# A change to a kernel

A Trainium2 kernel in Tile for eight cores. Each change is traced through the code before it is run; then its result is given, and at the end why.

## The inputs

From the reference program:

~~~python
D_MODEL = 2048
BATCH = 1
SEQ = 256
DEPTH = 1
HEAD_DIM = 128
ATTN_Q_HEADS = 16
ATTN_KV_HEADS = 4
ATTN_GROUP = ATTN_Q_HEADS // ATTN_KV_HEADS
IDX_HEADS = 16
IDX_DIM = 64
TOPK_MAX = 256
Q_BLOCK = 128
RET_HEADS = 8
RET_QK_DIM = 128
RET_V_DIM = 256
RET_CHUNK = 128
ROPE_BASE = 10000.0
D_FF = 4 * D_MODEL
EPS = 1e-6
ATTN_W = ATTN_Q_HEADS * HEAD_DIM
KV_W = ATTN_KV_HEADS * HEAD_DIM
IDX_Q_W = IDX_HEADS * IDX_DIM
RET_QK_W = RET_HEADS * RET_QK_DIM
RET_V_W = RET_HEADS * RET_V_DIM
IN_SPLITS = (ATTN_W, KV_W, KV_W, IDX_Q_W, IDX_DIM, IDX_HEADS,
             RET_QK_W, RET_QK_W, RET_V_W, RET_V_W, D_MODEL, D_MODEL)
D_IN = ATTN_W + 2 * KV_W + IDX_Q_W + IDX_DIM + IDX_HEADS + 2 * RET_QK_W + 2 * RET_V_W + 2 * D_MODEL
kernel_name = "hybrid_dsa_retention_gated_block"
_drawn_inputs = setup_float32
def setup_float32(seed: int = 0) -> dict:
    key = jax.random.key(0)
    ks = jax.random.split(key, 14)
    def w(k, shape, fan_in):
        return jax.random.normal(k, shape, jnp.float32) * fan_in ** -0.5
    def gain(k, shape):
        return 1.0 + 0.02 * jax.random.normal(k, shape, jnp.float32)
    return {
        "x": jax.random.normal(ks[0], (BATCH, SEQ, D_MODEL), jnp.float32),
        "ln1_g": gain(ks[1], (DEPTH, D_MODEL)),
        "w_in": w(ks[2], (DEPTH, D_MODEL, D_IN), D_MODEL),
        "q_norm_g": gain(ks[3], (DEPTH, HEAD_DIM)),
        "k_norm_g": gain(ks[4], (DEPTH, HEAD_DIM)),
        "ret_gn_g": gain(ks[5], (DEPTH, RET_V_W)),
        "ret_gn_b": 0.02 * jax.random.normal(ks[6], (DEPTH, RET_V_W), jnp.float32),
        "w_up_attn": w(ks[7], (DEPTH, ATTN_W, D_MODEL), ATTN_W),
        "w_up_ret": w(ks[8], (DEPTH, RET_V_W, D_MODEL), RET_V_W),
        "w_out": w(ks[9], (DEPTH, D_MODEL, D_MODEL), D_MODEL),
        "ln2_g": gain(ks[10], (DEPTH, D_MODEL)),
        "w_ff1": w(ks[11], (DEPTH, D_MODEL, D_FF), D_MODEL),
        "w_ff2": w(ks[12], (DEPTH, D_FF, D_MODEL), D_FF),
    }
def setup_float32(seed=0):
    import zlib
    import numpy as np
    out = dict(_drawn_inputs(seed))
    spreads = {}
    factors = {'ln1_g': 2.672,
     'q_norm_g': 8.0,
     'k_norm_g': 8.0,
     'ret_gn_g': 8.0,
     'ret_gn_b': 8.0,
     'ln2_g': 9.87}
    for name, (base, spread) in spreads.items():
        noise = np.random.default_rng([zlib.crc32(name.encode()), seed]).standard_normal(out[name].shape)
        drawn = base * np.exp(spread * noise) if base else spread * noise
        out[name] = __import__('jax').numpy.asarray(drawn.astype(out[name].dtype))
    for name, factor in factors.items():
        out[name] = (out[name] * factor).astype(out[name].dtype)
    return out
def setup_inputs():
    return {k: jnp.asarray(v).astype(jnp.bfloat16) for k, v in setup_float32(0).items()}
~~~

## The kernel

This version passes the check below. Lines that stand in the diff are not repeated here, as marked.

~~~python
import numpy as np
from concourse import bass, mybir
BF = mybir.dt.bfloat16
F32 = mybir.dt.float32
ACTF = mybir.ActivationFunctionType
ALU = mybir.AluOpType
AX = mybir.AxisListType
G8 = [list(range(8))]
D = 2048
EPS = 1e-6
NEG = -1e30
O_AQ, O_AK, O_AV, O_IQ, O_IK, O_IW = 0, 2048, 2560, 3072, 4096, 4160
O_RQ, O_RK, O_RV, O_RG, O_GA, O_GB = 4176, 5200, 6224, 8272, 10320, 12368
SCALE = 128 ** -0.5
def input_shard_spec():
    return {}
def _tables():
    pos = np.arange(256, dtype=np.float64)
    inv = 10000.0 ** (-np.arange(0, 128, 2, dtype=np.float64) / 128)
    ang = pos[:, None] * inv[None]
    cs = np.stack([np.cos(ang), np.sin(ang)], 1)
    rot = np.zeros((8, 256, 2, 2, 64), np.float32)
    for h in range(8):
        lg = np.log(1.0 - 2.0 ** (-5.0 - h))
        gq = np.exp(lg * pos)
        gk = np.exp(-lg * pos) * SCALE
        rot[h, :, :, 0] = cs * gq[:, None, None]
        rot[h, :, :, 1] = cs * gk[:, None, None]
    s = np.arange(128)
    tri = (s[None, :] >= s[:, None]).astype(np.float32)
    con = np.concatenate([np.eye(128, dtype=np.float32), tri, np.ones((128, 128), np.float32), tri], 1)
    ca = np.zeros((8, 32, 256), np.float32)
    for c in range(8):
        for t in range(2):
            for i in range(16):
                ca[c, t * 16 + i] = np.where(np.arange(256) <= t * 128 + 16 * c + i, 0.0, NEG)
    return rot, con, ca
def kernel(tc, ins, outs):
    nc = tc.nc
    V, S, P, T, Y = nc.vector, nc.scalar, nc.gpsimd, nc.tensor, nc.sync
    rot_np, con_np, ca_np = _tables()
    rot_d = nc.inline_tensor(rot_np, name="rot_tab")
    con_d = nc.inline_tensor(con_np, name="con_tab")
    ca_d = nc.inline_tensor(ca_np, name="ca_tab")
    pid = nc.partition_id()
    c256 = pid * 256
# ... lines 47 to 52 stand in the diff
    w_o = ins["w_out"][0].rearrange("(k p) n -> p k n", p=128)
    w_1 = ins["w_ff1"][0].rearrange("(k p) n -> p k n", p=128)
# ... lines 55 to 70 stand in the diff
        e_a = ap.tile([128, 8, 2, 256], BF, name="e_a")
# ... lines 72 to 140 stand in the diff
                for t in range(2):
                    T.transpose(ptx[:, k4, t * 128:(t + 1) * 128], xt[:, t, k * 128:(k + 1) * 128], idb[:])
            for k4 in range(4):
# ... lines 144 to 180 stand in the diff
        for t in range(2):
            T.transpose(pti[:, t * 128:(t + 1) * 128], iqk[:, t, 0:128], idf)
# ... lines 183 to 188 stand in the diff
                pl = pa.tile([128, 512], F32, name="pl", tag="pa")
                T.matmul(pl[:, 0:n], iqT[h * 64:(h + 1) * 64, t * 128:(t + 1) * 128], ikT[h * 64:(h + 1) * 64, 0:n], start=True, stop=True)
                if h == 0:
                    ts(sc[:, t, 0:n], pl[:, 0:n], 0.0, iwt[:, t, 0:1], ALU.max, ALU.mult)
                else:
                    tmp = wk.tile([128, 256], F32, name="stmp", tag="f256", bufs=6)
                    ts(tmp[:, 0:n], pl[:, 0:n], 0.0, iwt[:, t, 1:2], ALU.max, ALU.mult)
                    V.tensor_tensor(sc[:, t, 0:n], sc[:, t, 0:n], tmp[:, 0:n], ALU.add)
# ... lines 197 to 212 stand in the diff
            xin = psr[t][:, 0:256].rearrange("p (q h d) -> p q h d", q=2, h=2)
            t1 = wk.tile([128, 2, 2, 64], F32, name="rt1", tag="f256", bufs=6)
            t2 = wk.tile([128, 2, 2, 64], F32, name="rt2", tag="f256", bufs=6)
            for h in range(2):
                V.scalar_tensor_tensor(t1[:, :, h], xin[:, :, h], r[:, t:t + 1], rot[:, t, 0], ALU.mult, ALU.mult)
                V.scalar_tensor_tensor(t2[:, :, h], xin[:, :, h], r[:, t:t + 1], rot[:, t, 1], ALU.mult, ALU.mult)
# ... lines 219 to 273 stand in the diff
        T.matmul(py[:, 1], inn[:, 256:384], rv[:, 1], start=False, stop=True)
        orb = cp.tile([128, 2, 256], BF, name="orb")
        for t in range(2):
            st = wk.tile([128, 6], F32, name="st", tag="st")
            V.bn_stats(st[:], py[:, t])
            mv = wk.tile([128, 2], F32, name="mv", tag="mv")
            V.bn_aggr(mv[:], st[:])
            rsd = wk.tile([128, 1], F32, name="rsd", tag="rsd")
            ts(mv[:, 1:2], mv[:, 1:2], EPS, 0.0, ALU.add, ALU.add)
            P.tensor_tensor(rsd[:], mv[:, 1:2], mh[:, 0:1], ALU.pow)
            yn = wk.tile([128, 256], F32, name="yn", tag="f256", bufs=6)
# ... lines 285 to 290 stand in the diff
                T.transpose(pto[:, f, t * 128:(t + 1) * 128], orb[:, t, f * 128:(f + 1) * 128], idb[:])
        orT = cp.tile([128, 2, 256], BF, name="orT")
        V.tensor_copy(orT[:], pto[:])
        send(e_r[:], orT[:], repeat="R p f t -> S p R f t")
        pta = pt.tile([128, 6, 128], BF, name="pta", tag="pt")
        for h in range(3):
            for t in range(2):
# ... lines 298 to 381 stand in the diff
            px = pm.tile([128, 2, 128], F32, name="px", tag="pm")
# ... lines 383 to 394 stand in the diff
                T.matmul(pss2[:, t:t + 1], x2q[:, ct, hs[t]], onesb[:], start=(ct == 0), stop=(ct == 1))
# ... lines 396 to 433 stand in the diff
                T.matmul(pz[:], e_h[t][:, k // 8, k % 8], w2[k // 16][:, k % 16], start=(k == 0), stop=(k == 63))
            ob = cp.tile([128, 256], BF, name=f"ob{t}")
            V.scalar_tensor_tensor(ob[:], pz[:], r2[:, t:t + 1], x2k[:, t], ALU.mult, ALU.add)
            send(e_o[t], ob[:], repeat="R p f -> S p R f")
            Y.dma_start(out_d[t * 128:(t + 1) * 128, :], e_o[t].rearrange("p r f -> p (r f)"))
        cc2_cm.__exit__(None, None, None)
~~~

## The check

Each version is built for the chip and then run in the instruction-level simulator with its race detector on. The run must end, and the outputs must be finite and agree with the reference within bounds. A version can fail by a data race, a semaphore race, a deadlock, NaN or inf, wrong values, a read of memory that it has not written, or a refusal by the build. The simulator fills memory that was never written with NaN and refuses most reads of bytes that still belong to an earlier tile. Tile gives a tile its slot at its first write; tiles of one tag take their slots in the order in which the code first writes them, while other ready work may be reordered; a deadlock over slots is found when the kernel is built. The race detector takes semaphore waits and drains, with what follows from them, as order. Queue order serves between TensorE's matmuls and transposes, except in the row-tile case below; on another engine it does not order a compute instruction's write after an earlier compute instruction's read, whatever the distance. It also counts as data races, when nothing orders them, two engines on one PSUM bank and 32-partition quadrant, reads included; two matmuls from different row tiles of one tiling mode into one bank and quadrant; and two Pool instructions in which different Q7 cores both read or both write the same 16 partitions, the cores being counted from each operand's start partition. A wait on an engine's compute instruction covers its earlier compute instructions. Most reads of SBUF or PSUM bytes last written under another tensor's name are refused, padding included.

## Change 1, to the kernel above

~~~diff
--- before.py
+++ after.py
@@ -47,6 +47,7 @@
     c128 = pid * 128
     kvo = (pid // 2) * 128
     x_d = ins["x"][0]
+    xv = x_d.rearrange("(t p) d -> p t d", p=128)
     w_in = ins["w_in"][0].rearrange("(k p) n -> p k n", p=128)
     w_ua = ins["w_up_attn"][0].rearrange("(k p) n -> p k n", p=128)
     w_ur = ins["w_up_ret"][0].rearrange("(k p) n -> p k n", p=128)
@@ -55,16 +56,26 @@
     w_2 = ins["w_ff2"][0].rearrange("(k p) n -> p k n", p=128)
     out_d = outs[0][0]
     ds = bass.ds
+    SYNC = mybir.DependencyInfo(mybir.DependencyClass.Sync, mybir.DependencyReason.DATA)
+    hist = []
+    def load(out, in_, lag=3, slow=False):
+        i = Y.dma_start(out, in_, allow_slow_non_contiguous=slow)
+        if len(hist) >= lag:
+            tc.add_manual_dep(i.ins, hist[-lag].ins.name, SYNC, reason="bounded loads in flight")
+        hist.append(i)
     def ts(out, in0, s1, s2, op0, op1):
         return V.tensor_scalar(out, in0, s1, s2, op0, op1)
+    def mul(out, in0, s1):
+        return V.tensor_scalar(out, in0, s1, 0.0, ALU.mult, ALU.add)
     with (
         tc.sbuf_pool(name="cst", bufs=1) as cp,
         tc.sbuf_pool(name="agb", bufs=1) as ap,
         tc.sbuf_pool(name="wk", bufs=2) as wk,
-        tc.sbuf_pool(name="w2", bufs=1) as wp2,
+        tc.sbuf_pool(name="wgt", bufs=1) as wp,
         tc.psum_pool(name="pm", bufs=4) as pm,
         tc.psum_pool(name="pt", bufs=2) as pt,
         tc.psum_pool(name="pa", bufs=2) as pa,
+        tc.manual_schedule(engines={mybir.EngineType.PE, mybir.EngineType.SP}),
     ):
         e_b = ap.tile([128, 2, 256], BF, name="e_b")
         e_r = ap.tile([128, 8, 2, 256], BF, name="e_r", tag="e_ro")
@@ -72,69 +83,77 @@
         e_m = [ap.tile([128, 8, 2, 128], BF, name=f"e_m{h}") for h in range(2)]
         e_x = [ap.tile([128, 8, 2, 128], BF, name=f"e_x{h}") for h in range(2)]
         e_s = ap.tile([128, 8, 2], F32, name="e_s")
-        rs_o = ap.tile([16, 2, 256], F32, name="rs_o")
+        rs_o = ap.tile([32, 256], F32, name="rs_o")
         sc = ap.tile([128, 2, 256], F32, name="sc")
-        lp = wp2
-        xt = lp.tile([128, 2, D], BF, name="xt", tag="sE")
-        xv = x_d.rearrange("(t p) d -> p t d", p=128)
-        con = cp.tile([128, 512], F32, name="con")
-        g1t = cp.tile([128, 16], BF, name="g1t")
-        for j in range(2):
-            Y.dma_start(xt[:, :, j * 1024:(j + 1) * 1024], xv[:, :, j * 1024:(j + 1) * 1024])
-        S.dma_start(con[:], con_d[:])
-        S.dma_start(g1t[:], ins["ln1_g"][0].rearrange("(k p) -> p k", p=128), allow_slow_non_contiguous=True)
-        wi = lp.tile([128, 16, 194], BF, name="wi")
-        Y.dma_start(wi[:, :, 0:128], w_in[:, :, ds(O_IQ + c128, 128)])
-        Y.dma_start(wi[:, :, 128:192], w_in[:, :, O_IK:O_IK + 64])
-        Y.dma_start(wi[:, :, 192:194], w_in[:, :, ds(O_IW + pid * 2, 2)], allow_slow_non_contiguous=True)
-        wr = lp.tile([128, 16, 512], BF, name="wr", tag="sA")
-        Y.dma_start(wr[:, :, 0:128], w_in[:, :, ds(O_RQ + c128, 128)])
-        Y.dma_start(wr[:, :, 128:256], w_in[:, :, ds(O_RK + c128, 128)])
-        Y.dma_start(wr[:, :, 256:512], w_in[:, :, ds(O_RV + c256, 256)])
-        rot = cp.tile([128, 2, 2, 2, 64], F32, name="rot", tag="c4")
-        for t in range(2):
-            S.dma_start(rot[:, t], rot_d[ds(pid, 1), t * 128:(t + 1) * 128].rearrange("o p a b d -> p (o a) b d"))
-        wa = lp.tile([128, 16, 512], BF, name="wa", tag="sB")
-        Y.dma_start(wa[:, :, 0:256], w_in[:, :, ds(O_AQ + c256, 256)])
-        Y.dma_start(wa[:, :, 256:384], w_in[:, :, ds(O_AK + kvo, 128)])
-        Y.dma_start(wa[:, :, 384:512], w_in[:, :, ds(O_AV + kvo, 128)])
-        wg = lp.tile([128, 16, 256], BF, name="wg", tag="sD")
-        Y.dma_start(wg[:], w_in[:, :, ds(O_RG + c256, 256)])
-        qkg = cp.tile([128, 2, 128], BF, name="qkg")
-        S.dma_start(qkg[:, 0], ins["q_norm_g"][0].partition_broadcast(128))
-        S.dma_start(qkg[:, 1], ins["k_norm_g"][0].partition_broadcast(128))
-        gn = cp.tile([128, 2, 256], BF, name="gn")
-        S.dma_start(gn[:, 0], ins["ret_gn_g"][0][ds(c256, 256)].partition_broadcast(128))
-        S.dma_start(gn[:, 1], ins["ret_gn_b"][0][ds(c256, 256)].partition_broadcast(128))
-        wab = lp.tile([128, 16, 2, 256], BF, name="wab", tag="sC")
-        Y.dma_start(wab[:, :, 0], w_in[:, :, ds(O_GA + c256, 256)])
-        Y.dma_start(wab[:, :, 1], w_in[:, :, ds(O_GB + c256, 256)])
-        xo = cp.tile([128, 2, 256], BF, name="xo", tag="c1a")
-        S.dma_start(xo[:], x_d[:, ds(c256, 256)].rearrange("(t p) d -> p t d", p=128))
-        g2t = cp.tile([128, 2], BF, name="g2t")
-        S.dma_start(g2t[:], ins["ln2_g"][0][ds(c256, 256)].rearrange("(k p) -> p k", p=128), allow_slow_non_contiguous=True)
-        wur = wp2.tile([128, 16, 256], BF, name="wur", tag="sU")
-        Y.dma_start(wur[:], w_ur[:, :, ds(c256, 256)])
-        wua = wp2.tile([128, 16, 256], BF, name="wua", tag="sV")
-        Y.dma_start(wua[:], w_ua[:, :, ds(c256, 256)])
-        wo = wp2.tile([128, 16, 256], BF, name="wo")
-        Y.dma_start(wo[:], w_o[:, :, ds(c256, 256)])
-        idf = con[:, 0:128]
-        m3 = con[:, 128:512]
         idb = cp.tile([128, 128], BF, name="idb")
-        V.tensor_copy(idb[:], idf)
+        P.memset(idb[:], 0.0)
+        P.affine_select(out=idb[:], in_=idb[:], compare_op=ALU.not_equal, fill=1.0, base=0, pattern=[[-1, 128]], channel_multiplier=1)
         ones = cp.tile([128, 128], F32, name="ones")
         V.memset(ones[:], 1.0)
         onesb = cp.tile([128, 1], BF, name="onesb")
         V.memset(onesb[:], 1.0)
         mh = cp.tile([128, 3], F32, name="mh")
         V.memset(mh[:], -0.5)
+        g1r = cp.tile([16, 128], BF, name="g1r")
+        S.dma_start(g1r[:], ins["ln1_g"][0].rearrange("(k p) -> k p", p=128))
+        xt = wp.tile([128, 2, D], BF, name="xt", tag="sE")
+        wg = wp.tile([128, 16, 256], BF, name="wg", tag="sD")
+        for j in range(4):
+            load(xt[:, :, j * 512:(j + 1) * 512], xv[:, :, j * 512:(j + 1) * 512], lag=6)
+            load(wg[:, j * 4:(j + 1) * 4], w_in[:, j * 4:(j + 1) * 4, ds(O_RG + c256, 256)], lag=6)
+        wi = wp.tile([128, 16, 194], BF, name="wi")
+        load(wi[:, :, 192:194], w_in[:, :, ds(O_IW + pid * 2, 2)], slow=True, lag=5)
+        for j in range(2):
+            ks = slice(j * 8, j * 8 + 8)
+            load(wi[:, ks, 0:128], w_in[:, ks, ds(O_IQ + c128, 128)], lag=4)
+            load(wi[:, ks, 128:192], w_in[:, ks, O_IK:O_IK + 64], lag=4)
+        con = cp.tile([128, 512], F32, name="con")
+        load(con[:], con_d[:])
+        wr = wp.tile([128, 16, 512], BF, name="wr", tag="sA")
+        rot = cp.tile([128, 2, 2, 2, 64], F32, name="rot", tag="c4")
+        for j in range(2):
+            ks = slice(j * 8, j * 8 + 8)
+            load(wr[:, ks, 0:128], w_in[:, ks, ds(O_RQ + c128, 128)])
+            load(wr[:, ks, 128:256], w_in[:, ks, ds(O_RK + c128, 128)])
+            load(wr[:, ks, 256:512], w_in[:, ks, ds(O_RV + c256, 256)])
+            load(rot[:, j], rot_d[ds(pid, 1), j * 128:(j + 1) * 128].rearrange("o p a b d -> p (o a) b d"))
+        ca = cp.tile([32, 256], F32, name="ca")
+        load(ca[:], ca_d[ds(pid, 1)].rearrange("o p s -> (o p) s"))
+        wa = wp.tile([128, 16, 512], BF, name="wa", tag="sB")
+        qkg = cp.tile([128, 2, 128], BF, name="qkg")
+        gn = cp.tile([128, 2, 256], BF, name="gn")
+        for j in range(2):
+            ks = slice(j * 8, j * 8 + 8)
+            load(wa[:, ks, 0:256], w_in[:, ks, ds(O_AQ + c256, 256)])
+            load(wa[:, ks, 256:384], w_in[:, ks, ds(O_AK + kvo, 128)])
+            load(wa[:, ks, 384:512], w_in[:, ks, ds(O_AV + kvo, 128)])
+            load(qkg[:, j], ins["q_norm_g" if j == 0 else "k_norm_g"][0].partition_broadcast(128))
+            load(gn[:, j], ins["ret_gn_g" if j == 0 else "ret_gn_b"][0][ds(c256, 256)].partition_broadcast(128))
+        wab = wp.tile([128, 16, 2, 256], BF, name="wab", tag="sC")
+        for g, o in enumerate((O_GA, O_GB)):
+            for j in range(2):
+                ks = slice(j * 8, j * 8 + 8)
+                load(wab[:, ks, g], w_in[:, ks, ds(o + c256, 256)])
+        xo = cp.tile([128, 2, 256], BF, name="xo", tag="c1a")
+        load(xo[:], x_d[:, ds(c256, 256)].rearrange("(t p) d -> p t d", p=128))
+        g2t = cp.tile([128, 2], BF, name="g2t")
+        load(g2t[:], ins["ln2_g"][0][ds(c256, 256)].rearrange("(k p) -> p k", p=128), slow=True)
+        wur = wp.tile([128, 16, 256], BF, name="wur", tag="sU")
+        wua = wp.tile([128, 16, 256], BF, name="wua", tag="sV")
+        wo = wp.tile([128, 16, 256], BF, name="wo")
+        for w, d in ((wur, w_ur), (wua, w_ua), (wo, w_o)):
+            for j in range(2):
+                ks = slice(j * 8, j * 8 + 8)
+                load(w[:, ks], d[:, ks, ds(c256, 256)])
         g1f = cp.tile([128, 16], F32, name="g1f")
-        V.tensor_copy(g1f[:], g1t[:])
         V.memset(sc[:], 0.0)
-        hhl = lp.tile([128, 2, 16, 256], BF, name="hhl", tag="sH")
+        V.memset(rs_o[:], 0.0)
+        hhl = wp.tile([128, 2, 16, 256], BF, name="hhl", tag="sH")
         hh, hl = hhl[:, 0], hhl[:, 1]
-        for kq in range(4):
+        ptg = pa.tile([128, 16], BF, name="ptg", tag="pa")
+        T.transpose(ptg[:], g1r[:], idb[0:16, 0:16])
+        V.tensor_copy(g1f[:], ptg[:])
+        def trans_x(kq):
             ptx = pt.tile([128, 4, 256], BF, name="ptx", tag="pt")
             for k4 in range(4):
                 k = kq * 4 + k4
@@ -144,37 +163,65 @@
                 k = kq * 4 + k4
                 S.activation(hh[:, k], ptx[:, k4], ACTF.Copy, scale=g1f[:, k:k + 1])
                 V.scalar_tensor_tensor(hl[:, k], ptx[:, k4], g1f[:, k:k + 1], hh[:, k], ALU.mult, ALU.subtract)
+        class Proj:
+            def __init__(self, w, n, lo=False):
+                self.ps = [pm.tile([128, 512], F32, name="ps", tag="pm") for _ in range(2)]
+                self.w, self.n = w, n
+                self.todo = []
+                if lo:
+                    for j in range(2):
+                        self.todo += [(hh, k) for k in range(j * 8, j * 8 + 8)] + [(hl, k) for k in range(j * 8, j * 8 + 8)]
+                else:
+                    self.todo = [(hh, k) for k in range(16)]
+                self.i = 0
+            def run(self, cnt):
+                for _ in range(cnt):
+                    src, k = self.todo[self.i]
+                    for t in range(2):
+                        T.matmul(self.ps[t][:, 0:self.n], src[:, k, t * 128:(t + 1) * 128], self.w[:, k, 0:self.n],
+                                 start=(self.i == 0), stop=(self.i == len(self.todo) - 1))
+                    self.i += 1
+        g3 = Proj(wg, 256)
+        trans_x(0)
+        trans_x(1)
+        g3.run(4)
+        trans_x(2)
+        g3.run(4)
+        trans_x(3)
+        g3.run(8)
         ms = cp.tile([128, 2], F32, name="ms")
         for t in range(2):
-            junk = wk.tile([128, D], mybir.dt.bfloat16, name="junk", tag="junk", bufs=1)
+            junk = wk.tile([128, D], BF, name="junk", tag="junk", bufs=1)
             S.activation(junk[:], xt[:, t], ACTF.Square, scale=float(D) ** -0.5, accum_out=ms[:, t:t + 1])
         r = cp.tile([128, 2], F32, name="r")
         ts(ms[:], ms[:], EPS, 0.0, ALU.add, ALU.add)
         P.tensor_tensor(r[:], ms[:], mh[:, 0:2], ALU.pow)
         rh = cp.tile([128, 2], F32, name="rh")
-        ts(rh[:], r[:], 0.5, 0.0, ALU.mult, ALU.add)
+        mul(rh[:], r[:], 0.5)
         rr = cp.tile([128, 2], F32, name="rr")
         V.tensor_tensor(rr[:], r[:], r[:], ALU.mult)
-        def proj(w, n, lo=False):
-            res = []
-            for t in range(2):
-                ps = pm.tile([128, 512], F32, name="ps", tag="pm")
-                res.append(ps)
-            nn = 32 if lo else 16
-            for i in range(nn):
-                k = i % 16
-                src = hh if i < 16 else hl
-                for t in range(2):
-                    T.matmul(res[t][:, 0:n], src[:, k, t * 128:(t + 1) * 128], w[:, k, 0:n], start=(i == 0), stop=(i == nn - 1))
-            return res
-        psi = proj(wi, 194, lo=True)
+        idf = con[:, 0:128]
+        m3 = con[:, 128:512]
+        g1 = Proj(wi, 194, lo=True)
+        g1.run(32)
+        psi = g1.ps
         iqk = cp.tile([128, 2, 256], F32, name="iqk", tag="c2a")
         iwt = cp.tile([128, 2, 2], F32, name="iwt")
         for t in range(2):
             S.activation(iqk[:, t, 0:128], psi[t][:, 0:128], ACTF.Copy)
-            ts(iqk[:, t, 128:192], psi[t][:, 128:192], r[:, t:t + 1], 0.0, ALU.mult, ALU.add)
-            ts(iqk[:, t, 192:256], psi[t][:, 128:192], r[:, t:t + 1], 0.0, ALU.mult, ALU.add)
+            S.activation(iqk[:, t, 128:192], psi[t][:, 128:192], ACTF.Copy, scale=r[:, t:t + 1])
+            mul(iqk[:, t, 192:256], psi[t][:, 128:192], r[:, t:t + 1])
             V.tensor_copy(iwt[:, t], psi[t][:, 192:194])
+        psg = g3.ps
+        sg = cp.tile([128, 2, 256], F32, name="sg", tag="c2d")
+        for t in range(2):
+            u = wk.tile([128, 256], F32, name="u", tag="f256", bufs=6)
+            v_ = wk.tile([128, 256], F32, name="v_", tag="f256", bufs=6)
+            S.activation(u[:], psg[t][:, 0:256], ACTF.Tanh, scale=rh[:, t:t + 1])
+            S.activation(v_[:], psg[t][:, 0:256], ACTF.Copy, scale=rh[:, t:t + 1])
+            V.scalar_tensor_tensor(sg[:, t], u[:], 1.0, v_[:], ALU.add, ALU.mult)
+        g2 = Proj(wr, 512)
+        g2.run(4)
         iqT = cp.tile([128, 256], F32, name="iqT", tag="c1b")
         ikT = cp.tile([128, 256], F32, name="ikT")
         pti = pt.tile([128, 512], F32, name="pti", tag="pt")
@@ -183,6 +230,7 @@
             T.transpose(pti[:, 256 + t * 128:256 + (t + 1) * 128], iqk[:, t, 128:256], idf)
         S.activation(iqT[:], pti[:, 0:256], ACTF.Copy)
         V.tensor_copy(ikT[:], pti[:, 256:512])
+        g2.run(2)
         for t in range(2):
             n = 128 * (t + 1)
             for h in range(2):
@@ -197,16 +245,18 @@
         cc_cm = tc.collective(
             replica_groups=G8,
             shared_outs=[rs_o[:], e_b[:], e_r[:], e_a[:], e_m[0][:], e_m[1][:], e_x[0][:], e_x[1][:], e_s[:]],
-            shared_ins=[sc[:]], sems=11)
+            shared_ins=[sc[:]], sems=12)
         cc = cc_cm.__enter__()
         sem_i = [0]
         def send(dst, src, **kw):
-            s = cc.sems[sem_i[0]]
+            sm_ = cc.sems[sem_i[0]]
             sem_i[0] += 1
-            n = cc.remote_dma_broadcast_einops(dst, src, remote_sem=s, **kw)
-            cc.wait_inc(s, n, acquire=[dst], acquire_for_writing=[src] if "reduce" in kw else [])
-        send(rs_o[:], sc[:], reduce="R (S i) t f -> S i t f", op=ALU.add)
-        psr = proj(wr, 512)
+            n = cc.remote_dma_broadcast_einops(dst, src, remote_sem=sm_, **kw)
+            cc.wait_inc(sm_, n, acquire=[dst], acquire_for_writing=[src] if "reduce" in kw else [])
+        send(rs_o[0:16, 0:128], sc[:, 0, 0:128], reduce="R (S i) f -> S i f", op=ALU.add)
+        send(rs_o[16:32, :], sc[:, 1], reduce="R (S i) f -> S i f", op=ALU.add)
+        g2.run(10)
+        psr = g2.ps
         rqk = cp.tile([128, 2, 2, 2, 64], BF, name="rqk")
         rv = cp.tile([128, 2, 256], BF, name="rv")
         for t in range(2):
@@ -219,55 +269,40 @@
             V.tensor_tensor(rqk[:, t, :, 0], t1[:, :, 0], t2[:, :, 1], ALU.subtract)
             V.tensor_tensor(rqk[:, t, :, 1], t1[:, :, 1], t2[:, :, 0], ALU.add)
             S.activation(rv[:, t], psr[t][:, 256:512], ACTF.Copy, scale=r[:, t:t + 1])
-        work = cp.tile([16, 2, 256], F32, name="work", tag="c2c")
-        bsel = cp.tile([16, 2, 256], BF, name="bsel")
-        for t in range(2):
-            n = 128 * (t + 1)
-            cat = wk.tile([16, 256], F32, name=f"cat{t}", tag="cat", bufs=2)
-            S.dma_start(cat[:], ca_d[ds(pid, 1), t * 16:(t + 1) * 16].rearrange("o p s -> (o p) s"))
-            V.tensor_tensor(work[:, t], rs_o[:, t], cat[:], ALU.add)
-            m8 = cp.tile([16, 8], F32, name=f"m8_{t}")
-            for _ in range(8):
-                V.max(m8[:], work[:, t, 0:n])
-                V.match_replace(work[:, t, 0:n], m8[:], work[:, t, 0:n], -3e38)
-            bt = wk.tile([16, 256], F32, name=f"bt{t}", tag="f256", bufs=6)
-            ts(bt[:], work[:, t], -2e38, NEG, ALU.is_gt, ALU.mult)
-            V.tensor_tensor(bsel[:, t], bt[:], cat[:], ALU.add)
-        send(e_b[:], bsel[:], repeat="R i t f -> S (R i) t f")
-        psa = proj(wa, 512)
-        aqk = cp.tile([128, 2, 3, 128], BF, name="aqk")
-        av = cp.tile([128, 2, 128], BF, name="av")
-        for t in range(2):
-            sq = wk.tile([128, 3, 128], F32, name="sq", tag="sq")
-            S.activation(sq[:], psa[t][:, 0:384].rearrange("p (h d) -> p h d", h=3), ACTF.Square, scale=128 ** -0.5)
-            s3 = wk.tile([128, 3], F32, name="s3", tag="s3")
-            V.reduce_sum(s3[:], sq[:], axis=AX.X)
-            rn = wk.tile([128, 3], F32, name="rn", tag="rn")
-            ts(rn[:], s3[:], rr[:, t:t + 1], EPS, ALU.mult, ALU.add)
-            P.tensor_tensor(rn[:], rn[:], mh[:], ALU.pow)
-            ts(rn[:], rn[:], r[:, t:t + 1], 0.0, ALU.mult, ALU.add)
-            for h in range(3):
-                V.scalar_tensor_tensor(aqk[:, t, h], psa[t][:, h * 128:(h + 1) * 128], rn[:, h:h + 1], qkg[:, h // 2], ALU.mult, ALU.mult)
-            S.activation(av[:, t], psa[t][:, 384:512], ACTF.Copy, scale=r[:, t:t + 1])
+        work = cp.tile([32, 256], F32, name="work", tag="c1c")
+        bsel = cp.tile([32, 256], BF, name="bsel")
+        V.tensor_tensor(work[:], rs_o[:], ca[:], ALU.add)
+        m8 = cp.tile([32, 8], F32, name="m8")
+        for _ in range(8):
+            V.max(m8[:], work[:])
+            V.match_replace(work[:], m8[:], work[:], -3e38)
+        bt = wk.tile([32, 256], F32, name="bt", tag="f256", bufs=6)
+        ts(bt[:], work[:], -2e38, NEG, ALU.is_gt, ALU.mult)
+        V.tensor_tensor(bsel[:], bt[:], ca[:], ALU.add)
+        send(e_b[:], bsel[:], repeat="R (t i) f -> S (R i) t f", sizes={"t": 2})
+        g4 = Proj(wa, 512)
+        g4.run(4)
         ptr = pt.tile([128, 4, 128], BF, name="ptr", tag="pt")
         for q in range(2):
             for t in range(2):
                 T.transpose(ptr[:, q * 2 + t], rqk[:, t, q].rearrange("p h d -> p (h d)"), idb[:])
         rT = cp.tile([128, 2, 256], BF, name="rT")
         S.activation(rT[:], ptr[:].rearrange("p (q t) d -> p q (t d)", q=2), ACTF.Copy)
+        g4.run(2)
+        ptx2 = pt.tile([128, 2, 256], BF, name="ptx2", tag="pt")
+        rbc = cp.tile([128, 256], F32, name="rbc", tag="c1b")
+        prb = pa.tile([128, 512], F32, name="prb", tag="pa")
+        for t in range(2):
+            dg = wk.tile([128, 128], F32, name="dg", tag="dg")
+            mul(dg[:], idf, rh[:, t:t + 1])
+            T.matmul(prb[:, t * 128:(t + 1) * 128], ones[:], dg[:], start=True, stop=True)
+        V.tensor_copy(rbc[:], prb[:, 0:256])
         pin = pa.tile([128, 512], F32, name="pin", tag="pa")
         T.matmul(pin[:, 0:256], rT[:, 1, 0:128], rT[:, 0, 0:256], start=True, stop=True)
         T.matmul(pin[:, 256:384], rT[:, 1, 128:256], rT[:, 0, 128:256], start=True, stop=True)
         inn = cp.tile([128, 384], BF, name="inn")
         V.tensor_tensor(inn[:], pin[:, 0:384], m3, ALU.mult)
-        psg = proj(wg, 256)
-        sg = cp.tile([128, 2, 256], F32, name="sg", tag="c2d")
-        for t in range(2):
-            u = wk.tile([128, 256], F32, name="u", tag="f256", bufs=6)
-            v_ = wk.tile([128, 256], F32, name="v_", tag="f256", bufs=6)
-            S.activation(u[:], psg[t][:, 0:256], ACTF.Tanh, scale=rh[:, t:t + 1])
-            S.activation(v_[:], psg[t][:, 0:256], ACTF.Copy, scale=rh[:, t:t + 1])
-            V.scalar_tensor_tensor(sg[:, t], u[:], 1.0, v_[:], ALU.add, ALU.mult)
+        g4.run(4)
         py = pa.tile([128, 2, 256], F32, name="py", tag="pa")
         T.matmul(py[:, 0], inn[:, 0:128], rv[:, 0], start=True, stop=True)
         T.matmul(py[:, 1], inn[:, 128:256], rv[:, 0], start=True, stop=False)
@@ -285,6 +320,31 @@
             V.scalar_tensor_tensor(yn[:], py[:, t], mv[:, 0:1], gn[:, 0], ALU.subtract, ALU.mult)
             V.scalar_tensor_tensor(yn[:], yn[:], rsd[:], gn[:, 1], ALU.mult, ALU.add)
             V.tensor_tensor(orb[:, t], yn[:], sg[:, t], ALU.mult)
+        g4.run(6)
+        psa = g4.ps
+        aqk = cp.tile([128, 2, 3, 128], BF, name="aqk")
+        av = cp.tile([128, 2, 128], BF, name="av")
+        for t in range(2):
+            sq = wk.tile([128, 3, 128], F32, name="sq", tag="sq", bufs=1)
+            S.activation(sq[:], psa[t][:, 0:384].rearrange("p (h d) -> p h d", h=3), ACTF.Square, scale=128 ** -0.5)
+            s3 = wk.tile([128, 3], F32, name="s3", tag="s3")
+            V.reduce_sum(s3[:], sq[:], axis=AX.X)
+            rn = wk.tile([128, 3], F32, name="rn", tag="rn")
+            ts(rn[:], s3[:], rr[:, t:t + 1], EPS, ALU.mult, ALU.add)
+            P.tensor_tensor(rn[:], rn[:], mh[:], ALU.pow)
+            mul(rn[:], rn[:], r[:, t:t + 1])
+            for h in range(3):
+                V.scalar_tensor_tensor(aqk[:, t, h], psa[t][:, h * 128:(h + 1) * 128], rn[:, h:h + 1], qkg[:, h // 2], ALU.mult, ALU.mult)
+            S.activation(av[:, t], psa[t][:, 384:512], ACTF.Copy, scale=r[:, t:t + 1])
+        ug = cp.tile([128, 2, 2, 256], F32, name="ug", tag="c4")
+        def gate(g, ct, pg):
+            for k in range(16):
+                T.matmul(pg[:, ct], wab[:, k, g, ct * 128:(ct + 1) * 128], hh[:, k], start=(k == 0), stop=(k == 15))
+            tg = wk.tile([128, 256], F32, name="tg", tag="f256", bufs=6)
+            V.tensor_tensor(tg[:], pg[:, ct], rbc[:], ALU.mult)
+            S.activation(ug[:, g, ct], tg[:], ACTF.Tanh)
+        pg0 = pm.tile([128, 2, 256], F32, name="pg", tag="pm")
+        gate(0, 0, pg0)
         pto = pt.tile([128, 2, 256], BF, name="pto", tag="pt")
         for f in range(2):
             for t in range(2):
@@ -298,84 +358,82 @@
                 T.transpose(pta[:, h * 2 + t], aqk[:, t, h], idb[:])
         aT = cp.tile([128, 3, 256], BF, name="aT")
         S.activation(aT[:], pta[:].rearrange("p (h t) d -> p h (t d)", h=3), ACTF.Copy)
+        gate(0, 1, pg0)
         pr = cp.tile([128, 2, 2, 256], BF, name="pr", tag="c2b")
-        for t in range(2):
+        def score(t, h):
             n = 128 * (t + 1)
-            for h in range(2):
-                pss = pa.tile([128, 512], F32, name="pss", tag="pa")
-                T.matmul(pss[:, 0:n], aT[:, h, t * 128:(t + 1) * 128], aT[:, 2, 0:n], start=True, stop=True)
-                sm = wk.tile([128, 256], F32, name="sm", tag="f256", bufs=6)
-                V.tensor_tensor(sm[:, 0:n], pss[:, 0:n], e_b[:, t, 0:n], ALU.add)
-                mx = wk.tile([128, 1], F32, name="mx", tag="mx")
-                V.reduce_max(mx[:], sm[:, 0:n], axis=AX.X)
-                nm = wk.tile([128, 1], F32, name="nm", tag="nm")
-                ts(nm[:], mx[:], -SCALE, 0.0, ALU.mult, ALU.add)
-                ls = wk.tile([128, 1], F32, name="ls", tag="ls")
-                pe = wk.tile([128, 256], F32, name="pe", tag="f256", bufs=6)
-                S.activation(pe[:, 0:n], sm[:, 0:n], ACTF.Exp, bias=nm[:], scale=SCALE, accum_out=ls[:])
-                rl = wk.tile([128, 1], F32, name="rl", tag="rl")
-                V.reciprocal(rl[:], ls[:])
-                ts(pr[:, h, t, 0:n], pe[:, 0:n], rl[:], 0.0, ALU.mult, ALU.add)
+            pss = pa.tile([128, 512], F32, name="pss", tag="pa")
+            T.matmul(pss[:, 0:n], aT[:, h, t * 128:(t + 1) * 128], aT[:, 2, 0:n], start=True, stop=True)
+            sm = wk.tile([128, 256], F32, name="sm", tag="f256", bufs=6)
+            V.tensor_tensor(sm[:, 0:n], pss[:, 0:n], e_b[:, t, 0:n], ALU.add)
+            mx = wk.tile([128, 1], F32, name="mx", tag="mx")
+            V.reduce_max(mx[:], sm[:, 0:n], axis=AX.X)
+            nm = wk.tile([128, 1], F32, name="nm", tag="nm")
+            mul(nm[:], mx[:], -SCALE)
+            ls = wk.tile([128, 1], F32, name="ls", tag="ls")
+            pe = wk.tile([128, 256], F32, name="pe", tag="f256", bufs=6)
+            S.activation(pe[:, 0:n], sm[:, 0:n], ACTF.Exp, bias=nm[:], scale=SCALE, accum_out=ls[:])
+            rl = wk.tile([128, 1], F32, name="rl", tag="rl")
+            V.reciprocal(rl[:], ls[:])
+            mul(pr[:, h, t, 0:n], pe[:, 0:n], rl[:])
+        pg1 = pm.tile([128, 2, 256], F32, name="pg", tag="pm")
+        for h in range(2):
+            for t in range(2):
+                score(t, h)
+        gate(1, 0, pg1)
         pTt = cp.tile([128, 2, 3, 128], BF, name="pTt")
         po = pa.tile([128, 2, 256], F32, name="po", tag="pa")
         oaT = cp.tile([128, 2, 256], BF, name="oaT")
-        for h in range(2):
+        def ptrans(h):
             ptp = pt.tile([128, 3, 128], BF, name="ptp", tag="pt")
             T.transpose(ptp[:, 0], pr[:, h, 0, 0:128], idb[:])
             T.transpose(ptp[:, 1], pr[:, h, 1, 0:128], idb[:])
             T.transpose(ptp[:, 2], pr[:, h, 1, 128:256], idb[:])
             S.activation(pTt[:, h], ptp[:], ACTF.Copy)
+        ptrans(0)
+        gate(1, 1, pg1)
+        ptrans(1)
+        for f in range(2):
+            for t in range(2):
+                T.transpose(ptx2[:, f, t * 128:(t + 1) * 128], xo[:, t, f * 128:(f + 1) * 128], idb[:])
+        for h in range(2):
             T.matmul(po[:, h, 0:128], av[:, 0], pTt[:, h, 0], start=True, stop=True)
             T.matmul(po[:, h, 128:256], av[:, 0], pTt[:, h, 1], start=True, stop=False)
             T.matmul(po[:, h, 128:256], av[:, 1], pTt[:, h, 2], start=False, stop=True)
         V.tensor_copy(oaT[:], po[:])
         send(e_a[:], oaT[:], repeat="R p f t -> S p R f t")
-        rbc = cp.tile([128, 256], F32, name="rbc", tag="c1b")
-        prb = pa.tile([128, 512], F32, name="prb", tag="pa")
-        for t in range(2):
-            dg = wk.tile([128, 128], F32, name="dg", tag="dg")
-            ts(dg[:], idf, rh[:, t:t + 1], 0.0, ALU.mult, ALU.add)
-            T.matmul(prb[:, t * 128:(t + 1) * 128], ones[:], dg[:], start=True, stop=True)
-        V.tensor_copy(rbc[:], prb[:, 0:256])
-        ug = cp.tile([128, 2, 2, 256], F32, name="ug", tag="c4")
-        for g in range(2):
-            pg = pm.tile([128, 2, 256], F32, name="pg", tag="pm")
-            for ct in range(2):
-                for k in range(16):
-                    T.matmul(pg[:, ct], wab[:, k, g, ct * 128:(ct + 1) * 128], hh[:, k], start=(k == 0), stop=(k == 15))
-                tg = wk.tile([128, 256], F32, name="tg", tag="f256", bufs=6)
-                V.tensor_tensor(tg[:], pg[:, ct], rbc[:], ALU.mult)
-                S.activation(ug[:, g, ct], tg[:], ACTF.Tanh)
-        ptx2 = pt.tile([128, 2, 256], BF, name="ptx2", tag="pt")
-        for f in range(2):
-            for t in range(2):
-                T.transpose(ptx2[:, f, t * 128:(t + 1) * 128], xo[:, t, f * 128:(f + 1) * 128], idb[:])
         xoT = cp.tile([128, 2, 256], F32, name="xoT")
         V.tensor_copy(xoT[:], ptx2[:])
         g2f = cp.tile([128, 2], F32, name="g2f")
         V.tensor_copy(g2f[:], g2t[:])
-        w1 = [wp2.tile([128, 16, 512], BF, name=f"w1_{j}", tag="s" + "AB"[j]) for j in range(2)]
+        g2h = cp.tile([128, 2], F32, name="g2h")
+        mul(g2h[:], g2f[:], 0.5)
+        xgT = cp.tile([128, 2, 256], F32, name="xgT")
+        for ct in range(2):
+            mul(xgT[:, ct], xoT[:, ct], g2f[:, ct:ct + 1])
+        w1 = [wp.tile([128, 16, 512], BF, name=f"w1_{j}", tag="s" + "AB"[j]) for j in range(2)]
         for j in range(2):
-            for q in range(2):
-                Y.dma_start(w1[j][:, q * 8:(q + 1) * 8], w_1[:, q * 8:(q + 1) * 8, ds(pid * 1024 + j * 512, 512)])
-        w2 = []
+            for q in range(4):
+                ks = slice(q * 4, q * 4 + 4)
+                load(w1[j][:, ks], w_1[:, ks, ds(pid * 1024 + j * 512, 512)])
         mT = [cp.tile([128, 2, 128], BF, name=f"mT{h}") for h in range(2)]
         hs = [slice(0, 128), slice(128, 256)]
+        pus = [pm.tile([128, 2, 2, 128], F32, name="pu", tag="pm") for _ in range(2)]
+        m1s = [wk.tile([128, 2, 128], F32, name="m1", tag="m1") for _ in range(2)]
+        def up(s, h):
+            w, e = ((wur, e_r), (wua, e_a))[s]
+            for ct in range(2):
+                for k in range(16):
+                    T.matmul(pus[h][:, s, ct], w[:, k, ct * 128:(ct + 1) * 128], e[:, k // 2, k % 2, hs[h]], start=(k == 0), stop=(k == 15))
         for h in range(2):
-            pu = pm.tile([128, 2, 2, 128], F32, name="pu", tag="pm")
-            for s, (w, e) in enumerate(((wur, e_r), (wua, e_a))):
-                for ct in range(2):
-                    for k in range(16):
-                        T.matmul(pu[:, s, ct], w[:, k, ct * 128:(ct + 1) * 128], e[:, k // 2, k % 2, hs[h]], start=(k == 0), stop=(k == 15))
-            m1 = wk.tile([128, 2, 128], F32, name="m1", tag="f256", bufs=6)
+            up(0, h)
+            V.scalar_tensor_tensor(m1s[h][:], ug[:, 1, :, hs[h]], 1.0, pus[h][:, 0], ALU.add, ALU.mult)
+        for h in range(2):
+            up(1, h)
             m2 = wk.tile([128, 2, 128], F32, name="m2", tag="f256", bufs=6)
-            V.scalar_tensor_tensor(m1[:], ug[:, 1, :, hs[h]], 1.0, pu[:, 0], ALU.add, ALU.mult)
-            V.scalar_tensor_tensor(m2[:], ug[:, 0, :, hs[h]], 1.0, pu[:, 1], ALU.add, ALU.mult)
-            V.tensor_tensor(mT[h][:], m1[:], m2[:], ALU.add)
+            V.scalar_tensor_tensor(m2[:], ug[:, 0, :, hs[h]], 1.0, pus[h][:, 1], ALU.add, ALU.mult)
+            V.tensor_tensor(mT[h][:], m1s[h][:], m2[:], ALU.add)
             send(e_m[h][:], mT[h][:], repeat="R p f t -> S p R f t")
-        for j in range(4):
-            w2.append(wp2.tile([128, 16, 256], BF, name=f"w2_{j}", tag="s" + "DEUV"[j]))
-            Y.dma_start(w2[j][:], w_2[:, j * 16:(j + 1) * 16, ds(c256, 256)])
         x2T = cp.tile([128, 2, 256], F32, name="x2T", tag="c2a")
         x2g = [cp.tile([128, 2, 128], BF, name=f"x2g{h}") for h in range(2)]
         for h in range(2):
@@ -383,12 +441,30 @@
             for ct in range(2):
                 for k in range(16):
                     T.matmul(px[:, ct], wo[:, k, ct * 128:(ct + 1) * 128], e_m[h][:, k // 2, k % 2], start=(k == 0), stop=(k == 15))
+                V.scalar_tensor_tensor(x2g[h][:, ct], px[:, ct], g2h[:, ct:ct + 1], xgT[:, ct, hs[h]], ALU.mult, ALU.add)
+            send(e_x[h][:], x2g[h][:], repeat="R p f t -> S p R f t")
             V.scalar_tensor_tensor(x2T[:, :, hs[h]], px[:], 0.5, xoT[:, :, hs[h]], ALU.mult, ALU.add)
-            for ct in range(2):
-                S.activation(x2g[h][:, ct], x2T[:, ct, hs[h]], ACTF.Copy, scale=g2f[:, ct:ct + 1])
-            send(e_x[h][:], x2g[h][:], repeat="R p f t -> S p R f t")
+        w2 = []
+        for j in range(4):
+            w2.append(wp.tile([128, 16, 256], BF, name=f"w2_{j}", tag="s" + "DEUV"[j]))
+            for q in range(2):
+                ks = slice(q * 8, q * 8 + 8)
+                load(w2[j][:, ks], w_2[:, j * 16 + q * 8:j * 16 + q * 8 + 8, ds(c256, 256)])
         x2q = cp.tile([128, 2, 256], BF, name="x2q", tag="c1a")
         S.activation(x2q[:], x2T[:], ACTF.Square, scale=float(D) ** -0.5)
+        e_h = [wp.tile([128, 8, 8, 128], BF, name=f"e_h{h}", tag="s" + "HC"[h]) for h in range(2)]
+        e_oo = ap.tile([128, 2, 8, 256], BF, name="e_oo", tag="e_ro")
+        e_o = [e_oo[:, 0], e_oo[:, 1]]
+        hT = [cp.tile([128, 8, 128], BF, name=f"hT{h}", tag="c2" + "ed"[h]) for h in range(2)]
+        def ff1(h, j):
+            pf = pm.tile([128, 4, 128], F32, name="pf", tag="pm")
+            for ct in range(4):
+                for k in range(16):
+                    T.matmul(pf[:, ct], w1[j][:, k, ct * 128:(ct + 1) * 128], e_x[h][:, k // 2, k % 2], start=(k == 0), stop=(k == 15))
+            rl_ = wk.tile([128, 4, 128], F32, name="rl_", tag="rl_")
+            S.activation(rl_[:], pf[:], ACTF.Relu)
+            V.tensor_tensor(hT[h][:, j * 4:(j + 1) * 4], rl_[:], rl_[:], ALU.mult)
+        ff1(0, 0)
         pss2 = pa.tile([128, 512], F32, name="pss2", tag="pa")
         for t in range(2):
             for ct in range(2):
@@ -396,38 +472,26 @@
         ssb = cp.tile([128, 2], F32, name="ssb")
         V.tensor_copy(ssb[:], pss2[:, 0:2])
         send(e_s[:], ssb[:], repeat="R p t -> S p R t")
+        cc_cm.__exit__(None, None, None)
+        cc2_cm = tc.collective(replica_groups=G8, shared_outs=[e_h[0][:], e_h[1][:], e_oo[:]], sems=4)
+        cc = cc2_cm.__enter__()
+        sem_i[0] = 0
         x2k = cp.tile([128, 2, 256], F32, name="x2k", tag="c2b")
         pxk = pt.tile([128, 2, 256], F32, name="pxk", tag="pt")
         for t in range(2):
             for ct in range(2):
                 T.transpose(pxk[:, t, ct * 128:(ct + 1) * 128], x2T[:, ct, hs[t]], idf)
         V.tensor_copy(x2k[:], pxk[:])
+        ff1(0, 1)
+        send(e_h[0][:], hT[0][:], repeat="R p f t -> S p R f t")
         s2 = cp.tile([128, 2], F32, name="s2")
         V.reduce_sum(s2[:], e_s[:].rearrange("p r t -> p t r"), axis=AX.X)
         r2 = cp.tile([128, 2], F32, name="r2")
         ts(s2[:], s2[:], EPS, 0.0, ALU.add, ALU.add)
         V.reciprocal(r2[:], s2[:])
-        e_h = [wp2.tile([128, 8, 8, 128], BF, name=f"e_h{h}", tag="s" + "HC"[h]) for h in range(2)]
-        e_oo = ap.tile([128, 2, 8, 256], BF, name="e_oo", tag="e_ro")
-        e_o = [e_oo[:, 0], e_oo[:, 1]]
-        hT = [cp.tile([128, 8, 128], BF, name=f"hT{h}", tag="c2" + "cd"[h]) for h in range(2)]
-        cc2_cm = None
-        for h in range(2):
-            for j in range(2):
-                pf = pm.tile([128, 4, 128], F32, name="pf", tag="pm")
-                for ct in range(4):
-                    for k in range(16):
-                        T.matmul(pf[:, ct], w1[j][:, k, ct * 128:(ct + 1) * 128], e_x[h][:, k // 2, k % 2], start=(k == 0), stop=(k == 15))
-                rl_ = wk.tile([128, 4, 128], F32, name="rl_", tag="rl_")
-                S.activation(rl_[:], pf[:], ACTF.Relu)
-                V.tensor_tensor(hT[h][:, j * 4:(j + 1) * 4], rl_[:], rl_[:], ALU.mult)
-            if h == 0:
-                cc_o = cc
-                cc_cm.__exit__(None, None, None)
-                cc2_cm = tc.collective(replica_groups=G8, shared_outs=[e_h[0][:], e_h[1][:], e_oo[:]], sems=4)
-                cc = cc2_cm.__enter__()
-                sem_i[0] = 0
-            send(e_h[h][:], hT[h][:], repeat="R p f t -> S p R f t")
+        ff1(1, 0)
+        ff1(1, 1)
+        send(e_h[1][:], hT[1][:], repeat="R p f t -> S p R f t")
         for t in range(2):
             pz = pm.tile([128, 256], F32, name="pz", tag="pm")
             for k in range(64):
~~~

### Trace

1. Inventory by hunk.
- `xv` moves up. `load` puts loads on SP with a Sync edge to the load `lag` back. `mul` is a shorthand. Pool `wgt` replaces `w2`. PE and SP run under `manual_schedule`.
- `rs_o` becomes [32, 256]. `idb` is built on Pool, `g1r` arrives as [16, 128], loads are split, and `rs_o` gets a memset.
- `Proj` replaces `proj`, and the gate projection `g3` runs first. `sems` goes from 11 to 12, with two reduce sends.
- Selection is one [32, 256] pass, and the `e_b` send has a new pattern.
- `gate`, `score`, `ptrans`, `up` and `ff1` are interleaved. New: `g2h`, `xgT`, tag `m1`, tag `c2e`, and an earlier exit of the first collective.

2. Does every `load` edge point backwards? The call is `tc.add_manual_dep(i.ins, hist[-lag].ins.name, SYNC, ...)`, made before `hist.append(i)`. The first six loads with lag 6 add nothing. Load 6 names load 0, load 7 names load 1, and load 8 (lag 5) names load 3. The `w1` loads name the third before them. Every named load is earlier on SP, so with the newer one waiting there is no cycle.

3. SP slots. `w1_0` takes `sA` from `wr`, whose last reader is `g2.run(10)`; `w1_1` takes `sB` from `wa`, read last by `g4.run(6)`. Both lie earlier in PE's order. `w2_0..3` take `sD`, `sE`, `sU`, `sV`: readers are `g3`, the transposes and Square of `xt`, and `up(0,·)`, `up(1,·)`. None of these readers needs a load that stands behind its successor in SP's queue.

4. Identity and gains. `P.memset(idb[:], 0.0)` is followed by `affine_select` with value p - f: nonzero keeps 0, zero fills 1. All operands start at partition 0, so each Q7 core owns the same 16 partitions in both. `T.transpose(ptg[:], g1r[:], idb[0:16, 0:16])` turns [16, 128] into [128, 16] in bf16; 16 is an even, unit-step count, the form the Trainium skill's PSUM page gives as landing at its own addresses. `g1f[p, k]` equals the old value.

5. `pm`, four banks, in first-write order. `g3` takes 0, 1 and `g1` takes 2, 3. `g2` needs `g3` back: the `sg` loop reads `psg` before `g2.run(4)`. `g4` needs `psi`, read by `iqk` and `iwt` earlier. `pg0`, `pg1` replace `psr`, read by the rotation loop. The two `pus` replace `psa`, the two `px` replace `pg`, `ff1(0,·)` replaces `pus`, `ff1(1,·)` replaces `px`, and `pz` follows. At each first write all earlier readers precede it in the code.

6. `pt` and `pa`. `ptx2` is declared early, but its first write comes after `ptrans(1)`, so it does not occupy a slot across `pto`, `pta` and `ptp`. It follows `ptp` 0, already copied to `pTt`. In `pa`: `ptg`, four `pl`, `prb`, `pin`, `py`, four `pss`, `po`, `pss2`. `py` needs `prb` back, and `V.tensor_copy(rbc[:], prb[:, 0:256])` precedes it. No cycle appears.

7. Accumulation in shared banks. Do interleaved groups clear each other's bits? Each `Proj` tile has a bank of its own. In `pg`, the ct 0 group ends at k=15 before ct 1 starts. In `pus[h]`, `up(0,h)` finishes both groups before `up(1,h)`. A later `first_mm` clears bits, not data, as the Trainium skill's PSUM page states, so closed sums survive. V's reads of `px[:, ct]` between groups are a same-bank pair within one tile, which Tile serialises.

8. Row tiles. `pl` for h=0 and h=1 use different row tiles. Each `pl` is a separate tile, and reuse of a bank follows V's read of the old one. The K=16 transpose into `ptg` is likewise read by V before its bank returns.

9. `Proj` contents. For `lo`, the list is hh 0..7, hl 0..7, hh 8..15, hl 8..15: 32 entries, start at 0, stop at 31. `g2` runs 4+2+10=16; `g4` runs 4+2+4+6=16; `g3` runs 4+4+8=16. `g3.run(4)` after `trans_x(1)` reads k 0..3, written already; the final eight read k 8..15 after `trans_x(3)`.

10. Reduce. `sc[:, 0, 0:128]` goes to `rs_o[0:16, 0:128]`, and `sc[:, 1]` to `rs_o[16:32, :]`. The block `rs_o[0:16, 128:256]` gets no send; who writes it? `V.memset(rs_o[:], 0.0)` before the collective, under the same name. The table there holds NEG for every t=0 row, so `work` is -1e30. Both received parts are acquired by `wait_inc`.

11. Selection. Eight rounds of eight mark 64 entries over 256 columns instead of 128 for t=0. Extra columns are -1e30, no higher than masked ones. A selected masked entry gives 0 + NEG and stays masked; an unselected one gives -2e30. Row 0 still keeps its one valid entry. The meaning is unchanged.

12. `e_b` send: `"R (t i) f -> S (R i) t f"` with t=2. Source partition t·16+i must land at partition R·16+i, plane t. One access pattern stepping 16 partitions in a later dim would misaddress, per the Trainium skill's DMA page. The lines name t explicitly by `sizes={"t": 2}`, and the einops call returns `n`, which `wait_inc` uses. How it splits is not printed; this remains a doubt, not a finding.

13. Semaphores. First collective: two `rs_o`, `e_b`, `e_r`, `e_a`, two `e_m`, two `e_x`, `e_s`, ten in all against 12. Second: two `e_h`, two `e_o`, four against 4. The earlier exit follows the `e_s` send and its wait, so the later reads of `e_s` and `e_x[1]` come after their acquires. `e_oo` replaces `e_r`, read last by `up(0,1)`; `e_h` replaces `hhl` and `wab`, read last by `gate`.

14. Space, bytes per partition. `wgt`: 104 KiB = 106496, plus `wi` 6208, is 112704. `agb`: 36864 + 64 = 36928. `cst`: large tiles 40.75 KiB = 41728, small ones about 15 of 32 to 64 bytes, 512. `wk`: junk 4096, f256 6144, `sq` 1536, `dg` 1024, `rl_` 4096, `m1` 2048, nine small tags twice at 32 bytes 576: 19520. Total 211392, against about 208 KiB. It fits by about 1,400 bytes.

15. Arithmetic of the output. `x2g` is px·(0.5·g2) + xo·g2, equal to (0.5·px + xo)·g2. `m1` has its own two slots, so both survive until `mT`. `hT` uses `c2e` and `c2d`; `sg` in `c2d` was read by `orb` long before. `rot` in `c4` is read before `ug` is written. `iqT` in `c1b` precedes `rbc`.

16. Forecast. No line leads to a failure. The riskiest new access is the read of `rs_o[0:16, 128:256]`, closed by `V.memset(rs_o[:], 0.0)`. Next comes the split of the `e_b` send, which would show as wrong values. The narrow space margin is third. A pass is expected.

Verdict before the run: it passes the check (chance of passing: 77 in 100).

### Result

The version passed the check.

## Why change 1 passed

A near version failed with a data race:

~~~text
concourse.bass_interp.WorkerRaceCondition: Worker process crashed during simulation: 1 (exit code 1), 2 (exit code 1), 4 (exit code 1), 5 (exit code 1), 6 (exit code 1), 7 (exit code 1), 8 (exit code 1)
Worker 1 raised bass_rust.RaceCondition: Multi-core race on sc_133: prior op issued by core 0, current op issued by core 2 (detected on core 0)
READ(sc_133) without proper synchronization with prior op WRITE(sc_133) which is core 0 DVE instruction #4, but this READ is only synchronized with core 0 DVE instructions through #0.
Prior Instruction I-212 : DVE Memset wait:S[DMAHOSTGEN0_88]>=16 out=[dt.float32@sc_133_set:[[512, 128], [1, 512]]] mode=Const constant=0  layer=timed_kernel
[cut]
~~~

From that version to this one:

~~~diff
--- before.py
+++ after.py
@@ -86,15 +86,4 @@
         rs_o = ap.tile([32, 256], F32, name="rs_o")
         sc = ap.tile([128, 2, 256], F32, name="sc")
-        cc_cm = tc.collective(
-            replica_groups=G8,
-            shared_outs=[rs_o[:], e_b[:], e_r[:], e_a[:], e_m[0][:], e_m[1][:], e_x[0][:], e_x[1][:], e_s[:]],
-            shared_ins=[sc[:]], sems=12)
-        cc = cc_cm.__enter__()
-        sem_i = [0]
-        def send(dst, src, **kw):
-            sm_ = cc.sems[sem_i[0]]
-            sem_i[0] += 1
-            n = cc.remote_dma_broadcast_einops(dst, src, remote_sem=sm_, **kw)
-            cc.wait_inc(sm_, n, acquire=[dst], acquire_for_writing=[src] if "reduce" in kw else [])
         idb = cp.tile([128, 128], BF, name="idb")
         P.memset(idb[:], 0.0)
@@ -254,4 +243,15 @@
                     ts(tmp[:, 0:n], pl[:, 0:n], 0.0, iwt[:, t, 1:2], ALU.max, ALU.mult)
                     V.tensor_tensor(sc[:, t, 0:n], sc[:, t, 0:n], tmp[:, 0:n], ALU.add)
+        cc_cm = tc.collective(
+            replica_groups=G8,
+            shared_outs=[rs_o[:], e_b[:], e_r[:], e_a[:], e_m[0][:], e_m[1][:], e_x[0][:], e_x[1][:], e_s[:]],
+            shared_ins=[sc[:]], sems=12)
+        cc = cc_cm.__enter__()
+        sem_i = [0]
+        def send(dst, src, **kw):
+            sm_ = cc.sems[sem_i[0]]
+            sem_i[0] += 1
+            n = cc.remote_dma_broadcast_einops(dst, src, remote_sem=sm_, **kw)
+            cc.wait_inc(sm_, n, acquire=[dst], acquire_for_writing=[src] if "reduce" in kw else [])
         send(rs_o[0:16, 0:128], sc[:, 0, 0:128], reduce="R (S i) f -> S i f", op=ALU.add)
         send(rs_o[16:32, :], sc[:, 1], reduce="R (S i) f -> S i f", op=ALU.add)
~~~

The risky place is the reduce sends from `sc`. With `reduce=`, each receiver pulls its slice out of all eight cores' `sc`, so one core's VectorE writes must be ordered before another core's reads. The `wait_inc` after the send does not supply that order: it concerns this core's later accesses, and for `sc` only later writes.

The passing version runs `cc_cm.__enter__()`, with `shared_ins=[sc[:]]`, after `V.memset(sc[:], 0.0)` and after the score loop's last `V.tensor_tensor(sc[:, t, 0:n], ...)`. Entry therefore hands peers a finished buffer.

The near version differs only in where that block stands: directly after `sc = ap.tile(...)`, before any write of `sc`. Its message fits: core 2's READ of `sc_133` meets core 0's DVE Memset, instruction #4 (I-212), while the read is synchronized with core 0's DVE only through #0.

The deciding rule, that entering the collective publishes to peers only what was written to `shared_ins` beforehand, comes from these two runs and the message. The kernel before the change entered after the score loop too; the change keeps that place while splitting one pull of `sc` into two and setting `sems=12`. No run on a chip is shown.

The trace in hindsight. The forecast was right. Its reasons were incomplete: step 10 followed `rs_o`, the destination, and settled on `V.memset(rs_o[:], 0.0)`. It never asked what orders peers' reads of `sc` after this core's writes, and step 13 counted semaphores and checked the exit and the reused tags, but not the entry.

Recounted: 10 semaphores then 4; 211392 bytes, leaving about 1,400 of about 212,800; 64 selected entries; 16 `k` steps for each of `g2`, `g3` and `g4`, and 32 for `g1`.

Step 12 rested on the unprinted split of `R (t i) f -> S (R i) t f`; the pass settles that doubt, and step 14's narrow margin, for the build and simulator only.

To carry over. When a `reduce=` broadcast is split, or its collective is moved, and, as here, only the entry publishes the source to peers, check that every write of the source named in `shared_ins` whose values the peers are to read stands before the collective's `__enter__()`, because the peers read that source and the sender's `wait_inc` does not order those reads after the writes.
